# A change to a kernel

A Trainium2 kernel in raw Bass. Each change is traced through the code before it is run; then its result is given, and at the end why.

## The inputs

From the reference program:

~~~python
D_MODEL = 1024
BATCH = 1
SEQ = 128
DEPTH = 2
DEC_BATCH = 1
DEC_SEQ = 256
PAST_LEN = 128
GRID_W = 64
Q_BLOCK = 128
EPS = 1e-6
ROPE_THETA = 10000.0
N_EVEN = (DEPTH + 1) // 2
N_ODD = DEPTH // 2
N_MOD = 6
HY_DIM = D_MODEL // 2
HY_ORDER = 2
FILT_EMB = 33
FILT_BANDS = (FILT_EMB - 1) // 2
FILT_HIDDEN = 64
HY_MIN_DECAY = math.log(1e-2) / 1.5
HY_MAX_DECAY = math.log(1e-2) / 0.3
GQA_HEADS = 8
GQA_KV_HEADS = 2
GQA_HEAD_DIM = 64
GQA_Q = GQA_HEADS * GQA_HEAD_DIM
GQA_KV = GQA_KV_HEADS * GQA_HEAD_DIM
EVEN_IN = (HY_ORDER + 1) * HY_DIM + GQA_Q + 2 * GQA_KV
EVEN_OUT = HY_DIM + GQA_Q
MLA_HEADS = 16
MLA_NOPE_DIM = 64
MLA_ROPE_DIM = 32
MLA_QK_DIM = MLA_NOPE_DIM + MLA_ROPE_DIM
MLA_V_DIM = 64
MLA_Q_RANK = 256
MLA_KV_RANK = 128
ODD_IN = MLA_Q_RANK + MLA_KV_RANK + MLA_ROPE_DIM
ODD_OUT = MLA_HEADS * MLA_V_DIM
N_EXPERTS = 16
N_GROUPS = 4
EXPERTS_PER_GROUP = N_EXPERTS // N_GROUPS
TOP_K = 2
D_EXPERT = 256
~~~

The reference program's inputs, by name, type and shape:

~~~text
x_prompt: float32 [1, 128, 1024]
x_sample: float32 [1, 256, 1024]
cache_gqa_k: float32 [1, 1, 128, 2, 64]
cache_gqa_v: float32 [1, 1, 128, 2, 64]
cache_mla_ckv: float32 [1, 1, 128, 128]
cache_mla_krope: float32 [1, 1, 128, 32]
c: float32 [1, 1024]
c_ctx: float32 [1024]
norm_mix: float32 [2, 1024]
norm_ffn: float32 [2, 1024]
w_mod: float32 [2, 1024, 6144]
b_mod: float32 [2, 6144]
ev_w_in: float32 [1, 1024, 2304]
ev_conv_w: float32 [1, 3, 1536]
ev_conv_b: float32 [1, 1536]
ev_filt_w1: float32 [1, 33, 64]
ev_filt_b1: float32 [1, 64]
ev_filt_w2: float32 [1, 64, 64]
ev_filt_b2: float32 [1, 64]
ev_filt_w3: float32 [1, 64, 2048]
ev_filt_b3: float32 [1, 2048]
ev_filt_freq: float32 [1, 64]
ev_hy_bias: float32 [1, 2, 512]
ev_q_norm: float32 [1, 64]
ev_k_norm: float32 [1, 64]
ev_w_out: float32 [1, 1024, 1024]
od_w_in: float32 [1, 1024, 416]
od_q_lora_norm: float32 [1, 256]
od_kv_lora_norm: float32 [1, 128]
od_w_uq: float32 [1, 256, 1536]
od_w_ukv: float32 [1, 128, 2048]
od_q_norm: float32 [1, 96]
od_k_norm: float32 [1, 96]
od_w_out: float32 [1, 1024, 1024]
router_w: float32 [1024, 16]
router_bias: float32 [16]
moe_w_gate: float32 [2, 16, 1024, 256]
moe_w_up: float32 [2, 16, 1024, 256]
moe_w_down: float32 [2, 16, 256, 1024]
~~~

## The kernel

This version passes the check below. Parts that the changes do not touch are left out, as marked.

~~~python
import math
from contextlib import ExitStack
import numpy as np
import concourse.bass as bass
from concourse import mybir
F32 = mybir.dt.float32
ALU = mybir.AluOpType
ACT = mybir.ActivationFunctionType
AXX = mybir.AxisListType.X
P = 128
D = 1024
KT = D // P
NPR, NSA, PAST = 128, 256, 128
T = NPR + NSA
NT = T // P
GRP = [0, 1, 1]
EPS = 1e-6
HY = D // 2
NCH = HY // P
HID, EMB = 64, 33
QH, KVH, HD = 8, 2, 64
MH, NOPE, ROPE, VD = 16, 64, 32, 64
# ... lines 23 to 25 left out
HG = 4
NE, DE, NG, EPG = 16, 256, 4, 4
GRID_W = 64
RING = 9
PIECE = 2048
HALF = 64
NPAIR = NE // 2
# ... lines 33 to 38 stand in the diff
ROUNDER = 1.5 * 2.0**23
SIN_MAX = 3.1415925
SH1, SC1, G1, SH2, SC2, G2 = range(6)
def halves(*vectors):
    return [(l, v, half) for l, v in vectors for half in range(2)]
# ... lines 44 to 56 left out
XT_BANKS, GU_BANKS, MT_BANKS, Y_BANKS = (0, 1), (2, 3), (4, 5), (6, 7)
def shape_constants():
# ... lines 59 to 61 left out
    c["slots"] = np.tile(np.arange(P), (P, 1))
# ... lines 63 to 78 left out
    cp, sp = odd_dft(NPR)
# ... lines 80 to 83 left out
    zs, ds = [], []
# ... lines 85 to 95 left out
        half, npair = width // 2, width // 4
# ... lines 97 to 111 left out
        self.turn = 0
# ... lines 113 to 126 left out
def build_step(nc, d, o):
# ... lines 128 to 130 left out
    NHG = MH // HG
    B = Banks()
    BANK_S, BANK_PT, BANK_O, BANK_M = [0, 1], [2, 3], [4, 5], [6, 7]
    def mod_stage(where, i, banks=None):
# ... lines 135 to 138 left out
        if 1 <= i <= len(chunks):
            l, v, half = chunks[i - 1]
            turn = banks and [banks[(i - 1) % 2], banks[i % 2]]
# ... lines 142 to 195 left out
    for g in range(NHG):
# ... lines 197 to 203 left out
        B.stage(f"mPT{g}", len(units_mla), BANK_PT)
        B.stage(f"mO{g}", NT, BANK_O)
        for (group, _), i in MLA_AT.items():
            if group == g:
                mod_stage("mla", i, BANK_M)
# ... lines 209 to 215 stand in the diff
    def mod_pieces(where):
        for l, v, half in CHUNKS[where]:
            c0 = v * D + half * 512
            for kh in range(2):
                w = d["w_mod"][l].rearrange("(p j) n -> p j n", j=KT)
                piece(f"mod{l}.{v}.{half}.{kh}", w[:, 4 * kh:4 * kh + 4, c0:c0 + 512], 4, 512)
    def out_pieces(l, w):
        w = w.rearrange("(j p) n -> p j n", p=P)
        for half in range(2):
            for kh in range(2):
                piece(f"out{l}.{half}.{kh}", w[:, 4 * kh:4 * kh + 4, half * 512:half * 512 + 512], 4, 512)
# ... lines 227 to 240 stand in the diff
    for q in (6, 7, 8, 0, 1, 2, 3, 4, 5):
        piece(f"in0.{q}", ev_in[:, :, 256 * q:256 * q + 256], KT, 256)
    mod_pieces("gqa")
    out_pieces(0, d["ev_w_out"][0])
    moe_pieces(0)
    od_in = d["od_w_in"][0].rearrange("(p j) n -> p j n", j=KT)
    for kh in range(2):
# ... lines 248 to 252 left out
    for i, entry in enumerate(pieces):
        filled_so_far[i % RING] += 16 * len(entry)
        goal.append(filled_so_far[i % RING])
    with ExitStack() as ctx:
        def sb(name, *shape):
            return ctx.enter_context(nc.sbuf_tensor(name, list(shape), F32))
        def sem(name):
            return ctx.enter_context(nc.semaphore(name))
# ... lines 261 to 265 left out
        ident = sb("ident", P, P)
# ... lines 267 to 275 left out
        routw = sb("routw", P, KT, NE)
        routb = sb("routb", P, NE)
        rank_e = sb("rank_e", P, NE)
        ssq = sb("ssq", P, 4, NT)
        gates = sb("gates", P, NT, 2)
        ids = sb("ids", P, NT)
# ... lines 282 to 288 stand in the diff
        negmax = sb("negmax", P, len(units_gqa))
        psumexp = sb("psumexp", P, len(units_gqa))
        rinv = sb("rinv", P, QH)
        ropeq = sb("ropeq", P, 2, 2, HD)
# ... lines 293 to 298 left out
        arena = sb("arena", P, 20224)
        h_rows = [nc.dram_tensor(f"h_rows{l}", [T, D], F32, kind="Internal").ap() for l in range(2)]
        y_rows = nc.dram_tensor("y_rows", [NROWS, D], F32, kind="Internal").ap()
        def view(off, *shape, parts=P):
            n = int(np.prod(shape))
            v = arena[0:parts, off:off + n]
            if len(shape) == 2:
                return v.rearrange("p (a b) -> p a b", b=shape[1])
            if len(shape) == 3:
                return v.rearrange("p (a b c) -> p a b c", b=shape[1], c=shape[2])
# ... lines 309 to 326 stand in the diff
        dfts = view(11264, 4, 2, NSA)
        uT = view(13312, 3 * NCH, T)
        qkv = view(17920, NT, QH * HD + 2 * KVH * HD)
        filt = view(6144, NT, 2, HY)
# ... lines 331 to 342 left out
        tmpa = view(16384, HY)
        tmpb = view(16896, HY)
# ... lines 345 to 373 left out
        mprobsT = view(11456, 2, 3, P)
        msq = view(12224, NT + 1, HG, QK)
        mrb = view(13760, 2, HG, ROPE)
        mtok = xn
# ... lines 378 to 385 stand in the diff
        filled = [sem(f"filled{b}") for b in range(8)]
        drained = [sem(f"drained{b}") for b in range(8)]
        piece_full = [sem(f"piece_full{s}") for s in range(RING)]
        piece_used = sem("piece_used")
        in_cond, in_x, in_mod, in_filt, in_filt3, in_dft, in_conv, in_attn, in_mla, in_mla_w = (
            sem(n) for n in ("in_cond", "in_x", "in_mod", "in_filt", "in_filt3", "in_dft", "in_conv", "in_attn", "in_mla", "in_mla_w"))
        cond_zero, cond_ready = sem("cond_zero"), sem("cond_ready")
        ones_set = sem("ones_set")
        modrow_used = sem("modrow_used")
        moda_ready = sem("moda_ready")
        squares = sem("squares")
        meansq = sem("meansq")
        rootsq = sem("rootsq")
        xn_ready = sem("xn_ready")
        sin_arg, sin_done = sem("sin_arg"), sem("sin_done")
        esq_ready, eroot, escale_ready = sem("esq_ready"), sem("eroot"), sem("escale_ready")
        sum_ready, esq_used = sem("sum_ready"), sem("esq_used")
        spec_done = sem("spec_done")
        conv_copied, conv_done = sem("conv_copied"), sem("conv_done")
        y_ready = sem("y_ready")
        qsq_ready, qvar, qroot, qk_ready = sem("qsq_ready"), sem("qvar"), sem("qroot"), sem("qk_ready")
        negmax_ready = sem("negmax_ready")
        inv_root, qk_turned = sem("inv_root"), sem("qk_turned")
        pv_done = sem("pv_done")
        x_mixed = sem("x_mixed")
        x_done = sem("x_done")
        score_ready = sem("score_ready")
        gates_ready = sem("gates_ready")
        in_route = sem("in_route")
# ... lines 415 to 421 stand in the diff
        xt_full = [per_layer("xt_full_a"), per_layer("xt_full_d")]
        xt_read = [per_layer("xt_read_a"), per_layer("xt_read_d")]
        gu_full, silu_ready, mid_ready = per_layer("gu_full"), per_layer("silu_ready"), per_layer("mid_ready")
        mt_full, mt_read = per_layer("mt_full"), per_layer("mt_read")
        y_full = per_layer("y_full")
        y_read = [per_layer("y_read_a"), per_layer("y_read_d")]
        y_stored = [per_layer("y_stored_even"), per_layer("y_stored_odd")]
        y_back = [sem(f"y_back{t}") for t in range(NT)]
        lora_sq, lora_var, lora_root, lora_ready = sem("lora_sq"), sem("lora_var"), sem("lora_root"), sem("lora_ready")
        stored = sem("stored")
        def blocks_of(eng, l):
            eng.wait_ge(plan_ready[l], 1)
            return eng.value_load(meta[0:1, l, 0:1], min_val=1, max_val=NOVER)
        def ring_view(i, shape, off=0):
# ... lines 436 to 442 left out
        def drained_wait(eng, stage, i=0):
            b, n = B[stage, i]
            eng.wait_ge(drained[b], n + 1)
        def drain_inc(ins, stage, i=0):
            ins.then_inc(drained[B[stage, i][0]], 1)
# ... lines 448 to 458 left out
        def mla_turn(eng, g, step, scr):
            nq, nkk = NT * HG, (NT + 1) * HG
            flat = lambda a: a.rearrange("p t h e -> p (t h) e")
            which, part = divmod(step - 4, 4)
# ... lines 463 to 470 left out
        def load(eng, s, dst, src):
            eng.dma_start(dst, src).then_inc(s, 16)
# ... lines 473 to 476 left out
        block = ctx.enter_context(nc.Block())
        @block.sync
        def _(sp):
            def send(i, entry):
                if i >= RING:
# ... lines 482 to 487 stand in the diff
                    expert = sp.value_load(meta[0:1, l, bass.ds(b + 1, 1)], min_val=0, max_val=NE - 1)
                    for kh in range(2):
# ... lines 490 to 501 stand in the diff
                    sp.wait_ge(x_done, NT)
                    for j in range(2):
                        load(sp, in_mla_w, w_q[:, j, :], d["od_w_uq"][0, j * P:(j + 1) * P, :])
                    load(sp, in_mla_w, w_kv, d["od_w_ukv"][0])
                if i == 0:
                    load(sp, in_filt3, w3[0:HID, :, :], d["ev_filt_w3"][0].rearrange("k (a b) -> k a b", b=HY))
# ... lines 508 to 521 left out
        def _(pool):
# ... lines 523 to 533 left out
            pool.dma_start(y_rows[NMAIN:NROWS, :], d["zero_row"].partition_broadcast(NROWS - NMAIN)).then_inc(rows_zeroed, 16)
            pool.dma_start(st_k[0, 0].rearrange("t h e -> t (h e)"), qkv[:, 0, QH * HD:QH * HD + KVH * HD]).then_inc(stored, 16)
            pool.dma_start(st_v[0, 0].rearrange("t h e -> t (h e)"), qkv[:, 0, QH * HD + KVH * HD:]).then_inc(stored, 16)
            for l in range(2):
                for i in range(6):
                    drained_wait(pool, f"hT{l}.1", i)
                load(pool, in_route, before, d["before"])
                load(pool, in_route, slots, d["slots"])
                load(pool, in_route, ids[:, :], d["ids"])
# ... lines 543 to 573 stand in the diff
                pool.drain()
                pool.wait_ge(y_stored[1][l], 16 * (NPAIR // 2))
                for t in range(NT):
                    for s in range(2):
                        pool.indirect_dma_start(y_of[s][:, t, :], None, y_rows, bass.IndirectOffsetOnAxis(ap=rows_out[:, 2 * t + s:2 * t + s + 1], axis=0)).then_inc(
                            y_back[t], 16)
                pool.wait_ge(x_done, NT * (l + 1))
                if l == 1:
                    break
                load(pool, in_mla, ckv_c, d["cache_mla_ckv"][0, 0])
# ... lines 584 to 604 left out
        def _(pe):
# ... lines 606 to 612 left out
            def weights(name, shape):
                i = at[name]
                pe.wait_ge(piece_full[i % RING], goal[i])
                return ring_view(i, shape)
            due = [0, piece_used]
            def piece_end(count=1):
                due[0] += count
# ... lines 620 to 625 left out
            def turn(out, src):
                mm = pe.transpose(out, src, ident[:, :])
                if due[0]:
                    mm.then_inc(due[1], due[0])
                    due[:] = [0, piece_used]
                return mm
            def mod_step(where, i):
# ... lines 633 to 652 left out
                if 1 <= i <= len(chunks):
                    l, v, half = chunks[i - 1]
                    row = modrow_of(where, i - 1)
                    drained_wait(pe, f"mod{l}.{v}.{half}")
# ... lines 657 to 693 left out
            def attention(tag, units, heads_n, lhs_q, rhs_k, v_of):
# ... lines 695 to 700 left out
                for i in range(n + 3):
                    if 2 <= i <= n + 1:
# ... lines 703 to 705 left out
                        drained_wait(pe, S, j)
# ... lines 707 to 715 left out
                    if i >= 3:
                        j = i - 3
                        t, h = units[j]
                        drained_wait(pe, PT, j)
# ... lines 720 to 734 left out
            def experts(l):
                nb = blocks_of(pe, l)
# ... lines 737 to 739 left out
                def turn_in(src, n):
                    for half in range(2):
                        if n is not None:
                            pe.wait_ge(xt_read[half][l], n)
                        for q in range(4):
                            mm = pe.transpose(ps[XT_BANKS[half]][:, q * P:(q + 1) * P], src[:, (4 * half + q) * P:(4 * half + q + 1) * P], ident[:, :])
                        mm.then_inc(xt_full[half][l], 1)
                def gate_up(kh, bank, xT, w):
                    for q in range(4):
                        k = 4 * kh + q
                        for f in range(2):
                            mm = product(bank[HALF * f:HALF * f + HALF, 0:2 * P].rearrange("p (a b) -> p a b", a=2), xT[:, k, :], w[:, :, q, P * f:P * f + P],
                                         start=k == 0, stop=k == KT - 1)
                    return mm
                def turn_mid(e, n):
                    pe.wait_ge(mid_ready[l], n)
                    mm = pe.transpose(ps[MT_BANKS[e % 2]][:, 0:P], mid[:, e % 2, :], ident[:, :])
                    mm.then_inc(mt_full[l], 1)
                def down(e, w, first_inc=None):
                    for ft in range(2):
# ... lines 760 to 786 stand in the diff
                    turn_mid(e, e + 1)
                def main_down(e):
                    pe.wait_ge(mt_read[l], e + 1)
# ... lines 790 to 830 stand in the diff
                for i in range(6):
                    drained_wait(pe, f"hT{l}.1", i)
                bank = claim(f"routerT{l}")
                for k in range(KT):
                    mm = product(bank[0:NE, 0:T], routw[:, k, :], hT[:, k, :], start=k == 0, stop=k == KT - 1)
                fill_inc(mm, f"routerT{l}")
                drained_wait(pe, f"routerT{l}")
# ... lines 838 to 920 left out
            for i in range(6):
                drained_wait(pe, "hT0.0", i)
# ... lines 923 to 942 left out
            for part, stage in enumerate(("vtok", "x1tok")):
                pe.wait_ge(conv_done, NCH * (part + 1))
# ... lines 945 to 949 left out
            for od in range(2):
                if od == 0:
                    for t in range(NT):
                        drained_wait(pe, "vtok", t)
                else:
                    for t in range(NT):
                        drained_wait(pe, "inv0", t)
# ... lines 957 to 1078 left out
            for g in range(NHG):
# ... lines 1080 to 1093 left out
                for t in range(NT):
                    drained_wait(pe, f"mqT{g}", t)
                for t in range(NT + 1):
                    drained_wait(pe, f"mkT{g}", t)
                if g + 1 < NHG:
                    project(g + 1)
                for t in range(NT + 1):
                    drained_wait(pe, f"mv{g}", t)
# ... lines 1102 to 1104 left out
            for g in range(NHG):
                for t in range(NT):
                    drained_wait(pe, f"mO{g}", t)
# ... lines 1108 to 1113 left out
            for i in range(2 * NT):
                drained_wait(pe, "moT", i)
# ... lines 1116 to 1118 left out
        def _(act):
# ... lines 1120 to 1143 left out
            def copy_out(stage, i, dst, src, **kw):
                filled_wait(act, stage, i)
                drain_inc(act.activation(dst, src, kw.pop("func", ACT.Copy), **kw), stage, i)
# ... lines 1147 to 1165 left out
            def modulate(l, which):
                act.wait_ge(moda_ready, MODA_ORDER.index((l, which)) + 1)
                sh = 0 if which == 0 else 3
                for i in range(0, 6, 2):
# ... lines 1170 to 1176 left out
                    drain_inc(ins, f"hT{l}.{which}", i)
# ... lines 1178 to 1180 left out
            def attention(tag, units):
# ... lines 1182 to 1184 left out
                for i, (t, h) in enumerate(units):
# ... lines 1186 to 1192 left out
                    drain_inc(ins, S, i)
# ... lines 1194 to 1199 left out
            def experts(l):
                nb = blocks_of(act, l)
                def rows_copy(dst, rows):
                    act.activation(dst, ps[XT_BANKS[0]][:, :].rearrange("p (a b) -> p a b", b=P)[:, :, 0:rows], ACT.Copy).then_inc(xt_read[0][l], 1)
                def silu(e):
# ... lines 1205 to 1212 stand in the diff
                        act.wait_ge(y_full[l], e - 1)
                    turned(e)
                def main_result(e):
                    c, row = e // 2, HALF * (e % 2)
# ... lines 1217 to 1223 stand in the diff
                    if e:
                        main_turned(e - 1)
                    act.wait_ge(gu_full[l], e + 1)
# ... lines 1227 to 1233 stand in the diff
                    if e:
# ... lines 1235 to 1252 stand in the diff
                copy_out(f"routerT{l}", 0, modrow[0:NE, 0:T], bank_of(f"routerT{l}")[0:NE, 0:T], func=ACT.Sigmoid)
                for i in range(6):
                    t, q = i // 2, i % 2
                    copy_out(f"htok{l}", i, htok[:, t, q * 512:q * 512 + 512], bank_of(f"htok{l}", i)[:, :])
                for i in range(3):
# ... lines 1258 to 1294 left out
            for m in range(3 * NCH):
                bank = filled_wait(act, "uT", m)
                act.activation(uc[:, m, :], bank[:, 0:T], ACT.Identity, bias=convT[:, 3, m:m + 1], scale=convT[:, 1, m:m + 1])
                drain_inc(act.activation(uT[:, m, :], bank[:, 0:T], ACT.Copy), "uT", m)
# ... lines 1299 to 1355 left out
        def _(dve):
            def settle():
                dve.drain()
            def bank_of(stage, i=0):
                return ps[B[stage, i][0]]
            def mod_step(where, i):
# ... lines 1362 to 1367 left out
                drain_inc(dve.tensor_tensor(modT[rows, l, v, :, :], bank[rows, 0:2 * KT].rearrange("p (a b) -> p a b", b=2),
# ... lines 1369 to 1378 left out
            def norm_tile(s, t):
                dve.wait_ge(squares, s * NT + t + 1)
                r = ssq[:, s, t:t + 1]
                dve.tensor_scalar(r, r, 1.0 / D, EPS, ALU.mult, ALU.add).then_inc(meansq, 1)
# ... lines 1383 to 1389 left out
            def modulate(l, which):
                settle()
                sh = 0 if which == 0 else 3
                for i in range(1, 6, 2):
# ... lines 1394 to 1400 left out
                    drain_inc(ins, f"hT{l}.{which}", i)
            def attention(tag, units, heads, o_dst):
# ... lines 1403 to 1406 left out
                for i in range(n + 3):
                    if 2 <= i <= n + 1:
# ... lines 1409 to 1418 left out
                        drain_inc(dve.tensor_copy(pT[:, j % 2, :, :].rearrange("p a b -> p (a b)")[:, 0:nk], bank[:, 0:nk]), PT, j)
# ... lines 1420 to 1431 left out
                    if i >= 3 and units[i - 3][1] == heads - 1:
# ... lines 1433 to 1436 left out
                        ins = dve.tensor_tensor(o_dst(t), bank[:, 0:heads * HD].rearrange("p (h e) -> p h e", e=HD),
                                                rinv[:, 0:heads].unsqueeze(2).broadcast_to([P, heads, HD]), ALU.mult)
                        drain_inc(ins, O, t)
            def mla_norm(g, step):
# ... lines 1441 to 1444 left out
                if step == 0:
                    for t in range(NT):
                        drained_wait(dve, f"mq{g}", t)
# ... lines 1448 to 1453 left out
                elif step == 2:
                    for t in range(NT + 1):
                        drained_wait(dve, f"mk{g}", t)
# ... lines 1457 to 1469 left out
            def out_projection(l):
                for half in range(2):
                    cols = slice(half * 512, half * 512 + 512)
                    for t in range(NT):
                        i = half * NT + t
                        if i == 0:
                            for h2 in range(2):
                                for c in range(2):
                                    drained_wait(dve, f"modsel{l}.{G1}.{h2}", c)
                        bank = filled_wait(dve, f"out{l}", i)
                        tmp = tmpa if i % 2 == 0 else tmpb
                        drain_inc(dve.tensor_tensor(tmp, bank[:, :], gb[:, GRP[t], cols], ALU.mult), f"out{l}", i)
                        settle()
                        dve.tensor_tensor(x[:, t, cols], x[:, t, cols], tmp, ALU.add).then_inc(x_mixed, 1)
                        if half == 1:
                            norm_tile(2 * l + 1, t)
            def route(l):
                col = lambda i, n: sml[:, i, 0:n]
# ... lines 1488 to 1494 left out
                drain_inc(dve.tensor_copy(scores, bank[:, 0:NT * NE]), f"router{l}")
# ... lines 1496 to 1538 left out
            def make_plan(l):
# ... lines 1540 to 1559 left out
                drain_inc(dve.tensor_copy(plan[:, 64:128], bank[:, 0:64]), f"rank{l}")
# ... lines 1561 to 1586 left out
                dve.tensor_copy(meta[0:1, l, 1:2 + NOVER], plan[0:1, 640:640 + NOVER + 1]).then_inc(plan_ready[l], 1)
# ... lines 1588 to 1608 left out
                for i in range(2 * NT):
                    t = i // 2
                    dve.tensor_scalar(hit[:, i, :], slots, place[:, i:i + 1], None, ALU.is_equal)
                    dve.tensor_scalar(plan[:, 256 + 8 * i:264 + 8 * i], slots[:, 0:NPAIR], block[:, i:i + 1], ids[:, t:t + 1], ALU.is_equal, ALU.mult)
                    dve.tensor_scalar(hit_over[:, i, :], slots[:, 0:HALF], place_o[:, i:i + 1], None, ALU.is_equal)
                    ins = dve.tensor_scalar(plan[:, 304 + 16 * i:304 + 16 * i + NOVER], slots[:, 0:NOVER], block_o[:, i:i + 1], ids[:, t:t + 1], ALU.is_equal, ALU.mult)
# ... lines 1615 to 1622 stand in the diff
                def rows_copy(dst, rows):
                    dve.tensor_copy(dst, ps[XT_BANKS[1]][:, :].rearrange("p (a b) -> p a b", b=P)[:, :, 0:rows]).then_inc(xt_read[1][l], 1)
                def middle(e):
                    dve.tensor_tensor(mid[:, e % 2, :], sil[:, e % 2, :], ps[GU_BANKS[e % 2]][:, P:2 * P], ALU.mult).then_inc(mid_ready[l], 1)
                def result(dst, e):
                    dve.tensor_copy(dst, ps[Y_BANKS[e % 2]][HALF:P, :]).then_inc(y_read[1][l], 1)
                def main_result(e):
                    c, row = e // 2, HALF * (e % 2)
                    dve.wait_ge(y_full[l], e + 1)
                    if c >= 2:
                        dve.wait_ge(y_stored[c % 2][l], 16 * (c // 2))
                    result(ysb[row:row + HALF, c % 2, 512:], e)
                dve.wait_ge(xt_full[1][l], 1)
                rows_copy(xgT[:, 0, 4:8, :], P)
                for e in range(NE):
                    dve.wait_ge(silu_ready[l], e + 1)
# ... lines 1639 to 1645 stand in the diff
                    if e:
# ... lines 1647 to 1658 stand in the diff
                for h2 in range(2):
                    for c in range(2):
                        drained_wait(dve, f"modsel{l}.{G2}.{h2}", c)
                for t in range(NT):
                    dve.wait_ge(y_back[t], 32 * (l + 1))
                    ya, yb = y_of[0][:, t, :], y_of[1][:, t, :]
                    dve.tensor_scalar(ya, ya, gates[:, t, 0:1], None, ALU.mult)
# ... lines 1666 to 1672 left out
            def moe(l):
# ... lines 1674 to 1688 left out
            for i in range(2):
                bank = filled_wait(dve, f"filt{i + 1}")
                drain_inc(dve.tensor_scalar(hid, bank[0:HID, 0:T], filtc[:, i:i + 1], filtc[:, 2:3], ALU.add, ALU.mult), f"filt{i + 1}")
# ... lines 1692 to 1702 left out
            for od in range(2):
                for t in range(NT):
                    for r in range(2):
                        bank = filled_wait(dve, f"filt3.{od}", 2 * t + r)
                        drain_inc(dve.tensor_tensor(filt[:, t, r, :], bank[:, :], decay[:, t, :], ALU.mult), f"filt3.{od}", 2 * t + r)
# ... lines 1708 to 1719 left out
                for g in range(2):
                    bank = filled_wait(dve, f"energy{od}", g)
                    drain_inc(dve.tensor_scalar(esc[:, g, :], bank[:, :], 0.5, EPS, ALU.mult, ALU.add), f"energy{od}", g)
# ... lines 1723 to 1730 left out
                for i in range(2 * NT):
                    ft, r = i // 2, i % 2
                    bank = filled_wait(dve, f"spec{od}", i)
                    ins = dve.tensor_tensor(H[:, od, r, ft, :], bank[:, :], esc[:, GRP[ft], :], ALU.mult)
                    drain_inc(ins, f"spec{od}", i)
# ... lines 1736 to 1739 left out
                if od == 0:
# ... lines 1741 to 1744 left out
                    drain_inc(ins, "convT")
# ... lines 1746 to 1749 left out
            for t in range(NT):
                for q in range(3):
                    drained_wait(dve, *(("qkv", q * NT + t) if q < 2 else ("qkv2", t)))
# ... lines 1753 to 1761 left out
            for t in range(NT):
# ... lines 1763 to 1766 left out
                ins = dve.tensor_tensor(v[:, QH:QKH, :], v[:, QH:QKH, :], qkgain[:, 1, :].unsqueeze(1).broadcast_to([P, KVH, HD]), ALU.mult)
# ... lines 1768 to 1771 left out
            for m in range(3 * NCH):
                drained_wait(dve, "uT", m)
# ... lines 1774 to 1777 left out
                for a, b in ((0, NPR), (NPR, T)):
                    ins = dve.scalar_tensor_tensor(out=uc[:, m, a:b - 1], in0=uT[:, m, a + 1:b], scalar=convT[:, 2, m:m + 1],
                                                   in1=uc[:, m, a:b - 1], op0=ALU.mult, op1=ALU.add)
                ins.then_inc(conv_done, 1)
            for od in range(2):
                for ft in range(NT):
                    Hr, Hi = H[:, od, 0, ft, :], H[:, od, 1, ft, :]
                    settle()
                    bank = filled_wait(dve, f"fwd{od}", 2 * ft)
                    dve.tensor_tensor(Y[:, ft, 0, :], bank[:, :], Hr, ALU.mult)
                    drain_inc(dve.tensor_tensor(Y[:, ft, 1, :], bank[:, :], Hi, ALU.mult), f"fwd{od}", 2 * ft)
                    bank = filled_wait(dve, f"fwd{od}", 2 * ft + 1)
                    dve.tensor_tensor(tmpa, bank[:, :], Hi, ALU.mult)
                    drain_inc(dve.tensor_tensor(tmpb, bank[:, :], Hr, ALU.mult), f"fwd{od}", 2 * ft + 1)
                    settle()
                    dve.tensor_tensor(Y[:, ft, 0, :], Y[:, ft, 0, :], tmpa, ALU.subtract)
                    dve.tensor_tensor(Y[:, ft, 1, :], Y[:, ft, 1, :], tmpb, ALU.add).then_inc(y_ready, 1)
                if od == 0:
                    for t in range(NT):
                        drained_wait(dve, "x1tok", t)
                        bank = filled_wait(dve, "inv0", t)
                        drain_inc(dve.tensor_tensor(vtok[:, t, :], bank[:, :], x1tok[:, t, :], ALU.mult), "inv0", t)
                else:
                    for c in range(NCH):
                        bank = filled_wait(dve, "inv1", c)
                        drain_inc(dve.tensor_tensor(hT[:, c, :], bank[:, 0:T], uc[:, 2 * NCH + c, :], ALU.mult), "inv1", c)
# ... lines 1804 to 1818 left out
            for t in range(NT):
                for c0, c1, i in ((0, QR, t), (QR, QR + KVR, NT + t)):
                    ins = dve.scalar_tensor_tensor(out=um[:, t, c0:c1], in0=um[:, t, c0:c1], scalar=statA[:, 1, i:i + 1],
# ... lines 1822 to 1844 left out
~~~

## The check

Each version is built for the chip and then run in the instruction-level simulator with its race detector on. The run must end, and the outputs must be finite and agree with the reference within bounds. A version can fail by a data race, a semaphore race, a deadlock, NaN or inf, wrong values, a read of memory that it has not written, or a refusal by the build. The simulator fills memory that was never written with NaN and refuses most reads of bytes that still belong to an earlier tile.

## Change 1, to the kernel above

~~~diff
--- before.py
+++ after.py
@@ -33,6 +33,8 @@
 NOVER = 11
 NMAIN = NE * HALF
 NROWS = NMAIN + NOVER * HALF
+EARLY = [(0, 0), (0, 1), (1, 0), (1, 1), (0, 2)]
+OVER_SLOT = (0, 1, 4)
 TWO_PI_A = 6.28125
 TWO_PI_B = float(np.float32(np.round((2 * math.pi - TWO_PI_A) * 2**20) / 2**20))
 TWO_PI_C = float(2 * math.pi - TWO_PI_A - TWO_PI_B)
@@ -209,7 +211,7 @@
     B.stage("moT", 2 * NT)
     B.stage("out1", 2 * NT)
     moe_stage(1)
-    pieces, at = [], {}
+    pieces, at, early = [], {}, {}
     def piece(name, src, *shape):
         at[name] = len(pieces)
         pieces.append([(src, 0, shape)])
@@ -227,14 +229,18 @@
     def moe_pieces(l):
         mod_pieces(f"ffn{l}")
         gate, up = (d[w][l].rearrange("e (p j) n -> e p j n", j=KT) for w in ("moe_w_gate", "moe_w_up"))
-        for e in range(NE + 1):
-            if e < NE:
-                for kh in range(2):
-                    k = slice(4 * kh, 4 * kh + 4)
-                    at[f"gu{l}.{e}.{kh}"] = len(pieces)
-                    pieces.append([(gate[e, :, k, :], 0, (4, DE)), (up[e, :, k, :], 4 * DE, (4, DE))])
-            if e:
-                piece(f"down{l}.{e - 1}", d["moe_w_down"][l, e - 1].rearrange("(j p) n -> p j n", p=P), 2, D)
+        at[f"moe{l}"] = len(pieces)
+        def part(e, kind):
+            if kind == 2:
+                return [(d["moe_w_down"][l, e].rearrange("(j p) n -> p j n", p=P), 0, (2, D))]
+            k = slice(4 * kind, 4 * kind + 4)
+            return [(gate[e, :, k, :], 0, (4, DE)), (up[e, :, k, :], 4 * DE, (4, DE))]
+        early[l] = [part(e, kind) for e, kind in EARLY]
+        order = [(e, kind) for n in range(NE + 1) for e, kind in ((n, 0), (n, 1), (n - 1, 2))]
+        for e, kind in order:
+            if 0 <= e < NE and (e, kind) not in EARLY:
+                at[f"w{l}.{e}.{kind}"] = len(pieces)
+                pieces.append(part(e, kind))
         at[f"after{l}"] = len(pieces)
     mod_pieces("start")
     ev_in = d["ev_w_in"][0].rearrange("(p j) n -> p j n", j=KT)
@@ -282,7 +288,7 @@
         pool_mark = sb("pool_mark", 1, 2)
         meta = ctx.enter_context(nc.sbuf_tensor("meta", [1, 2, 2 + NOVER], mybir.dt.int32))
         rows_in = ctx.enter_context(nc.sbuf_tensor("rows_in", [P, NPAIR], mybir.dt.int32))
-        rows_over = ctx.enter_context(nc.sbuf_tensor("rows_over", [P, NOVER], mybir.dt.int32))
+        rows_over = ctx.enter_context(nc.sbuf_tensor("rows_over", [P, NOVER + 1], mybir.dt.int32))
         row_now = ctx.enter_context(nc.sbuf_tensor("row_now", [P, 1], mybir.dt.int32))
         rows_out = ctx.enter_context(nc.sbuf_tensor("rows_out", [P, 2 * NT], mybir.dt.int32))
         statA = sb("statA", P, 2, 40)
@@ -309,18 +315,17 @@
             if len(shape) == 4:
                 return v.rearrange("p (a b c e) -> p a b c e", b=shape[1], c=shape[2], e=shape[3])
             return v
-        xg = view(0, 2, D)
-        xgT = view(2048, 2, KT, P)
-        sil = view(4096, 2, P)
-        mid = view(4352, 2, P)
-        midT = view(4608, 2, P)
-        ysb = view(4864, 2, D)
-        over_w = view(7168, 3, PIECE)
-        before, slots, onesr = (view(13312 + P * i, P) for i in range(3))
-        sml = view(13696, 8, 72)
-        plan = view(14272, 768)
-        hit = view(15040, 2 * NT, P)
-        hit_over = view(15808, 2 * NT, HALF)
+        xgT = view(0, 2, KT, P)
+        sil = view(2048, 2, P)
+        mid = view(2304, 2, P)
+        midT = view(2560, 2, P)
+        ysb = view(2816, 2, D)
+        before, onesr, slots = view(4864, P), view(4992, P), view(19968, P)
+        sml = view(5120, 8, 72)
+        plan = view(5696, 768)
+        hit = view(6464, 2 * NT, P)
+        hit_over = view(7232, 2 * NT, HALF)
+        early_w = view(7680, len(EARLY), PIECE)
         H = view(0, 2, 2, NT, HY)
         uc = view(6144, 3 * NCH, T)
         dftp = view(10752, 4, NPR)
@@ -378,8 +383,10 @@
         junk = view(12300, NT, QR + KVR)
         htok = xn
         y_of = [xn, hT[:, :, :].rearrange("p a b -> p (a b)").rearrange("p (a b) -> p a b", b=D)]
+        xg = [y_of[1][:, t, :] for t in range(NT)] + [htok[:, t, :] for t in range(NT)] + [y_of[1][:, t, :] for t in range(2)]
+        xg_over = y_of[1][:, 2, :]
         other_row = {"start": hT[:, :, :].rearrange("p a b -> p (a b)")[:, 0:512], "gqa": view(6144, 512),
-                     "ffn0": view(19000, 512), "mla": view(19508, 512), "ffn1": view(19000, 512)}
+                     "ffn0": view(19456, 512), "mla": view(19508, 512), "ffn1": view(19456, 512)}
         def modrow_of(where, i):
             return modrow[:, :] if i % 2 == 0 else other_row[where]
         ps = [ctx.enter_context(nc.psum_tensor(f"ps{b}", [P, 512], F32)) for b in range(8)]
@@ -415,7 +422,9 @@
         per_layer = lambda name: [sem(f"{name}{l}") for l in range(2)]
         plan_sums, plan_ready, hit_ready, rows_ready = per_layer("plan_sums"), per_layer("plan_ready"), per_layer("hit_ready"), per_layer("rows_ready")
         h_stored, rows_zeroed = sem("h_stored"), sem("rows_zeroed")
-        gathered = [per_layer("gathered_even"), per_layer("gathered_odd")]
+        gathered = [sem(f"gathered{c}") for c in range(NPAIR)]
+        early_full = [sem(f"early_full{i}") for i in range(len(EARLY))]
+        over_done = per_layer("over_done")
         over_gathered, row_ready = per_layer("over_gathered"), per_layer("row_ready")
         over_full = [per_layer(f"over_full{k}") for k in "ABC"]
         over_free = [per_layer(f"over_free{k}") for k in "AB"]
@@ -482,6 +491,18 @@
                     sp.wait_ge(piece_used, i - RING + 1)
                 for src, off, shape in entry:
                     sp.dma_start(ring_view(i, shape, off), src).then_inc(piece_full[i % RING], 16)
+            def send_early(l):
+                if l == 0:
+                    for c in range(NCH):
+                        drained_wait(sp, "inv1", c)
+                else:
+                    for t in range(NT):
+                        drained_wait(sp, f"mO{NHG - 1}", t)
+                for k, entry in enumerate(early[l]):
+                    for src, off, shape in entry:
+                        n = shape[0] * shape[1]
+                        dst = early_w[:, k, off:off + n].rearrange("p (a b) -> p a b", b=shape[1])
+                        sp.dma_start(dst, src).then_inc(early_full[k], 16)
             def send_over(l):
                 nb = blocks_of(sp, l)
                 with sp.Fori(0, nb) as b:
@@ -490,12 +511,15 @@
                         sp.wait_ge(over_free[kh][l], b + 1)
                         for w, which in enumerate(("moe_w_gate", "moe_w_up")):
                             src = d[which][l][bass.ds(expert, 1), :, :].rearrange("e (p j) n -> p (e j) n", j=KT)[:, 4 * kh:4 * kh + 4, :]
-                            dst = over_w[:, kh, 4 * DE * w:4 * DE * (w + 1)].rearrange("p (j n) -> p j n", n=DE)
+                            dst = early_w[:, OVER_SLOT[kh], 4 * DE * w:4 * DE * (w + 1)].rearrange("p (j n) -> p j n", n=DE)
                             sp.dma_start(dst, src).then_inc(over_full[kh][l], 16)
-                    sp.wait_ge(y_full[l], b + NE)
+                    sp.wait_ge(over_done[l], b + 1)
                     src = d["moe_w_down"][l][bass.ds(expert, 1), :, :].rearrange("e (j p) n -> p (e j) n", p=P)
-                    sp.dma_start(over_w[:, 2, :].rearrange("p (j n) -> p j n", n=D), src).then_inc(over_full[2][l], 16)
+                    sp.dma_start(early_w[:, OVER_SLOT[2], :].rearrange("p (j n) -> p j n", n=D), src).then_inc(over_full[2][l], 16)
             for i, entry in enumerate(pieces):
+                for l in range(2):
+                    if i == at[f"moe{l}"]:
+                        send_early(l)
                 if i == at["after0"]:
                     send_over(0)
                 if i == at["after0"] + 8:
@@ -543,31 +567,28 @@
                 for i in range(6):
                     drained_wait(pool, f"htok{l}", i)
                 pool.dma_start(h_rows[l].rearrange("(t p) n -> p t n", p=P), htok[:, :, :]).then_inc(h_stored, 16)
-                nb = blocks_of(pool, l)
-                def gather(c):
-                    pool.indirect_dma_start(xg[:, c % 2, :], None, h_rows[l], bass.IndirectOffsetOnAxis(ap=rows_in[:, c:c + 1], axis=0)).then_inc(
-                        gathered[c % 2][l], 16)
                 pool.wait_ge(h_stored, 16 * (l + 1))
                 pool.wait_ge(rows_zeroed, 16)
                 pool.wait_ge(rows_ready[l], 1)
-                gather(0)
-                gather(1)
                 for c in range(NPAIR):
-                    if c + 2 < NPAIR:
-                        pool.wait_ge(xt_full[1][l], c + 1)
-                        gather(c + 2)
-                    for half in range(2):
-                        pool.wait_ge(y_read[half][l], 2 * c + 2)
-                    pool.dma_start(y_rows[P * c:P * c + P, :], ysb[:, c % 2, :]).then_inc(y_stored[c % 2][l], 16)
+                    if c >= 2 * NT:
+                        pool.wait_ge(xt_full[1][l], c - 2 * NT + 1)
+                    pool.indirect_dma_start(xg[c], None, h_rows[l], bass.IndirectOffsetOnAxis(ap=rows_in[:, c:c + 1], axis=0)).then_inc(
+                        gathered[c], 16)
+                drained_wait(pool, f"idx{l}")
+                pool.wait_ge(xt_full[1][l], 3)
+                pool.indirect_dma_start(xg_over, None, h_rows[l], bass.IndirectOffsetOnAxis(ap=rows_over[:, 0:1], axis=0)).then_inc(
+                    over_gathered[l], 16)
+                nb = blocks_of(pool, l)
                 with pool.Fori(0, nb) as b:
                     pool.wait_ge(row_ready[l], b + 1)
-                    pool.wait_ge(xt_full[1][l], b + NPAIR)
+                    pool.wait_ge(xt_full[1][l], b + (NPAIR + 1))
                     pool.tensor_tensor(pool_mark[:, :], pool_mark[:, :], pool_mark[:, :], ALU.mult)
                     pool.drain()
-                    pool.indirect_dma_start(xg[:, 0, :], None, h_rows[l], bass.IndirectOffsetOnAxis(ap=row_now[:, :], axis=0)).then_inc(
+                    pool.indirect_dma_start(xg_over, None, h_rows[l], bass.IndirectOffsetOnAxis(ap=row_now[:, :], axis=0)).then_inc(
                         over_gathered[l], 16)
-                    for half in range(2):
-                        pool.wait_ge(y_read[half][l], b + (NE + 1))
+                    pool.wait_ge(over_done[l], b + 2)
+                    pool.wait_ge(y_read[1][l], b + (NE + 1))
                     pool.dma_start(y_rows[bass.ds(b * HALF + NMAIN, HALF), :], ysb[0:HALF, 0, :]).then_inc(y_stored[0][l], 16)
                 pool.wait_ge(y_stored[0][l], nb * 16 + 16 * (NPAIR // 2))
                 pool.tensor_tensor(pool_mark[:, :], pool_mark[:, :], pool_mark[:, :], ALU.mult)
@@ -760,27 +781,38 @@
                         for half in range(2):
                             mm = product(ps[Y_BANKS[e % 2]][HALF * half:HALF * half + HALF, :], midT[:, e % 2, HALF * ft:HALF * ft + HALF],
                                          w[:, ft, 512 * half:512 * half + 512], start=ft == 0, stop=ft == 1)
-                            if ft == 0 and half == 0 and first_inc is not None:
+                            if ft == 0 and half == 1 and first_inc is not None:
                                 mm.then_inc(first_inc, 1)
                     return mm
                 def four(a):
                     return a.rearrange("p (w k n) -> p w k n", w=2, n=DE)
                 def main_turn(c):
-                    pe.wait_ge(gathered[c % 2][l], 16 * (c // 2 + 1))
-                    turn_in(xg[:, c % 2, :], c if c else None)
+                    if c < NPAIR:
+                        pe.wait_ge(gathered[c], 16 * (l + 1))
+                        turn_in(xg[c], c if c else None)
+                    else:
+                        pe.wait_ge(over_gathered[l], 16)
+                        turn_in(xg_over, c)
+                def expert_weights(e, kind, shape):
+                    if (e, kind) in EARLY:
+                        k = EARLY.index((e, kind))
+                        pe.wait_ge(early_full[k], (l + 1) * 16 * len(early[l][k]))
+                        return early_w[:, k, :].rearrange("p (a b) -> p a b", b=shape[1])
+                    return weights(f"w{l}.{e}.{kind}", shape)
                 def main_gate_up(e, kh):
                     if kh == 0:
                         for half in range(2):
                             pe.wait_ge(xt_read[half][l], e // 2 + 1)
                         if e >= 2:
                             pe.wait_ge(mid_ready[l], e - 1)
-                    w = four(weights(f"gu{l}.{e}.{kh}", (1, PIECE))[:, 0, :])
+                    w = four(expert_weights(e, kh, (1, PIECE))[:, 0, :])
                     mm = gate_up(kh, ps[GU_BANKS[e % 2]], xgT[:, e // 2 % 2, :, HALF * (e % 2):HALF * (e % 2) + HALF], w)
-                    if kh == 0:
+                    ringed = (e, kh) not in EARLY
+                    if kh:
+                        mm.then_inc(gu_full[l], 1)
+                        piece_end(int(ringed))
+                    elif ringed:
                         mm.then_inc(piece_used, 1)
-                    else:
-                        mm.then_inc(gu_full[l], 1)
-                        piece_end()
                 def main_mid(e):
                     if e >= 2:
                         pe.wait_ge(mt_read[l], e - 1)
@@ -790,41 +822,42 @@
                     if e >= 2:
                         for half in range(2):
                             pe.wait_ge(y_read[half][l], e - 1)
-                    mm = down(e, weights(f"down{l}.{e}", (2, D)))
+                    first_free = {1: over_free[0][l], 2: over_free[1][l], 3: over_done[l]}
+                    w = expert_weights(e, 2, (2, D))
+                    mm = down(e, w, first_free.get(e))
                     mm.then_inc(y_full[l], 1)
-                    piece_end()
-                for kind in range(2):
-                    turn(ps[XT_BANKS[0]][:, 0:P], ident[:, :]).then_inc(over_free[kind][l], 1)
+                    piece_end(int((e, 2) not in EARLY))
                 main_turn(0)
                 for e in range(NE):
                     main_gate_up(e, 0)
                     if e:
                         main_mid(e - 1)
                     main_gate_up(e, 1)
-                    if e % 2 == 0 and e // 2 + 1 < NPAIR:
+                    if e % 2 == 0:
                         main_turn(e // 2 + 1)
                     if e:
                         main_down(e - 1)
                 main_mid(NE - 1)
                 main_down(NE - 1)
                 turn(ps[MT_BANKS[0]][:, 0:P], ident[:, :])
+                pe.wait_ge(y_read[0][l], NE - 1)
                 with pe.Fori(0, nb) as b:
-                    pe.wait_ge(over_gathered[l], b * 16 + 16)
-                    turn_in(xg[:, 0, :], b + NPAIR)
                     for half in range(2):
                         pe.wait_ge(xt_read[half][l], b + (NPAIR + 1))
                     pe.wait_ge(mid_ready[l], b + NE)
                     for kh in range(2):
                         pe.wait_ge(over_full[kh][l], b * 32 + 32)
-                        mm = gate_up(kh, ps[GU_BANKS[0]], xgT[:, 0, :, 0:HALF], four(over_w[:, kh, :]))
+                        mm = gate_up(kh, ps[GU_BANKS[0]], xgT[:, 0, :, 0:HALF], four(early_w[:, OVER_SLOT[kh], :]))
                         mm.then_inc(gu_full[l] if kh else over_free[0][l], 1)
+                    pe.wait_ge(over_gathered[l], b * 16 + 32)
+                    turn_in(xg_over, None)
                     pe.wait_ge(mt_read[l], b + NE)
                     turn_mid(0, b + (NE + 1))
                     pe.wait_ge(mt_read[l], b + (NE + 1))
-                    for half in range(2):
-                        pe.wait_ge(y_read[half][l], b + NE)
+                    pe.wait_ge(over_done[l], b + 1)
+                    pe.wait_ge(y_read[1][l], b + NE)
                     pe.wait_ge(over_full[2][l], b * 16 + 16)
-                    mm = down(0, over_w[:, 2, :].rearrange("p (j n) -> p j n", n=D), over_free[1][l])
+                    mm = down(0, early_w[:, OVER_SLOT[2], :].rearrange("p (j n) -> p j n", n=D), over_free[1][l])
                     mm.then_inc(y_full[l], 1)
             def moe(l):
                 norm_transposes(l, 1)
@@ -1205,8 +1238,12 @@
                     act.activation(sil[:, e % 2, :], ps[GU_BANKS[e % 2]][:, 0:P], ACT.Silu).then_inc(silu_ready[l], 1)
                 def turned(e):
                     act.activation(midT[:, e % 2, :], ps[MT_BANKS[e % 2]][:, 0:P], ACT.Copy).then_inc(mt_read[l], 1)
-                def result(dst, e):
-                    act.activation(dst, ps[Y_BANKS[e % 2]][0:HALF, :], ACT.Copy).then_inc(y_read[0][l], 1)
+                def result(dst, e, done):
+                    act.activation(dst, ps[Y_BANKS[e % 2]][0:HALF, :], ACT.Copy).then_inc(done[l], 1)
+                def store(c):
+                    for half in range(2):
+                        act.wait_ge(y_read[half][l], 2 * c + 2)
+                    act.dma_start(y_rows[P * c:P * c + P, :], ysb[:, c % 2, :]).then_inc(y_stored[c % 2][l], 16)
                 def main_turned(e):
                     act.wait_ge(mt_full[l], e + 1)
                     if e >= 2:
@@ -1217,7 +1254,7 @@
                     act.wait_ge(y_full[l], e + 1)
                     if c >= 2:
                         act.wait_ge(y_stored[c % 2][l], 16 * (c // 2))
-                    result(ysb[row:row + HALF, c % 2, 0:512], e)
+                    result(ysb[row:row + HALF, c % 2, 0:512], e, y_read[0])
                 act.wait_ge(xt_full[0][l], 1)
                 rows_copy(xgT[:, 0, 0:4, :], P)
                 for e in range(NE):
@@ -1227,7 +1264,9 @@
                     if e >= 2:
                         act.wait_ge(mid_ready[l], e - 1)
                     silu(e)
-                    if e % 2 == 0 and e // 2 + 1 < NPAIR:
+                    if e % 2 and e >= 3:
+                        store((e - 3) // 2)
+                    if e % 2 == 0:
                         c = e // 2 + 1
                         act.wait_ge(xt_full[0][l], c + 1)
                         rows_copy(xgT[:, c % 2, 0:4, :], P)
@@ -1235,18 +1274,19 @@
                         main_result(e - 1)
                 main_turned(NE - 1)
                 main_result(NE - 1)
+                store(NPAIR - 1)
                 with act.Fori(0, nb) as b:
-                    act.wait_ge(xt_full[0][l], b + (NPAIR + 1))
-                    rows_copy(xgT[:, 0, 0:4, 0:HALF], HALF)
                     act.wait_ge(gu_full[l], b + (NE + 1))
                     act.wait_ge(mid_ready[l], b + NE)
                     silu(0)
+                    act.wait_ge(xt_full[0][l], b + (NPAIR + 2))
+                    rows_copy(xgT[:, 0, 0:4, 0:HALF], HALF)
                     act.wait_ge(mt_full[l], b + (NE + 1))
                     act.wait_ge(y_full[l], b + NE)
                     turned(0)
                     act.wait_ge(y_full[l], b + (NE + 1))
                     act.wait_ge(y_stored[0][l], b * 16 + 16 * (NPAIR // 2))
-                    result(ysb[0:HALF, 0, 0:512], 0)
+                    result(ysb[0:HALF, 0, 0:512], 0, over_done)
             def moe(l):
                 norm(l, 1, x_mixed, 2 * NT * (l + 1))
                 modulate(l, 1)
@@ -1615,8 +1655,9 @@
                 dve.drain().then_inc(hit_ready[l], 1)
                 bank = filled_wait(dve, f"idx{l}")
                 dve.tensor_copy(rows_in[:, :], bank[:, 0:NPAIR]).then_inc(rows_ready[l], 1)
-                dve.memset(rows_over[HALF:P, :], 0)
-                drain_inc(dve.tensor_copy(rows_over[0:HALF, :], bank[0:HALF, 16:16 + NOVER]), f"idx{l}")
+                dve.memset(rows_over[:, :], 0)
+                settle()
+                drain_inc(dve.tensor_copy(rows_over[0:HALF, 0:NOVER], bank[0:HALF, 16:16 + NOVER]), f"idx{l}")
                 settle()
             def experts(l):
                 nb = blocks_of(dve, l)
@@ -1639,7 +1680,7 @@
                     if e >= 2:
                         dve.wait_ge(mt_full[l], e - 1)
                     middle(e)
-                    if e % 2 == 0 and e // 2 + 1 < NPAIR:
+                    if e % 2 == 0:
                         c = e // 2 + 1
                         dve.wait_ge(xt_full[1][l], c + 1)
                         rows_copy(xgT[:, c % 2, 4:8, :], P)
@@ -1647,12 +1688,12 @@
                         main_result(e - 1)
                 main_result(NE - 1)
                 with dve.Fori(0, nb) as b:
-                    dve.tensor_copy(row_now[:, :], rows_over[:, bass.ds(b, 1)]).then_inc(row_ready[l], 1)
-                    dve.wait_ge(xt_full[1][l], b + (NPAIR + 1))
-                    rows_copy(xgT[:, 0, 4:8, 0:HALF], HALF)
+                    dve.tensor_copy(row_now[:, :], rows_over[:, bass.ds(b + 1, 1)]).then_inc(row_ready[l], 1)
                     dve.wait_ge(silu_ready[l], b + (NE + 1))
                     dve.wait_ge(mt_full[l], b + NE)
                     middle(0)
+                    dve.wait_ge(xt_full[1][l], b + (NPAIR + 2))
+                    rows_copy(xgT[:, 0, 4:8, 0:HALF], HALF)
                     dve.wait_ge(y_full[l], b + (NE + 1))
                     dve.wait_ge(y_stored[0][l], b * 16 + 16 * (NPAIR // 2))
                     result(ysb[0:HALF, 0, 512:], 0)
~~~

### Trace

1. Hunks in order.
   - Constants: EARLY (five weight parts) and OVER_SLOT (0, 1, 4).
   - Pieces: EARLY parts leave the ring, and `at["moe{l}"]` is new.
   - `rows_over` grows to 12 columns.
   - Arena: `over_w` is gone, MoE buffers are repacked, and `early_w = view(7680, 5, 2048)` is new. `xg` moves into `y_of`/`htok` tiles, and `other_row` for ffn0/ffn1 moves to 19456.
   - Semaphores: eight `gathered`, five `early_full`, and `over_done`.
   - SP: `send_early`; `send_over` targets early slots.
   - Pool: gathers run ahead; main stores are gone.
   - PE: early weights, a ninth turn-in, and a reordered overflow loop.
   - ACT: `store` and a reordered overflow loop.
   - DVE: whole `rows_over` memset, a ninth rows_copy, and a reordered overflow loop.

2. Piece order. n=0 gives (0,0), (0,1) and (-1,2); n=1 gives (1,0), (1,1), (0,2). The first five real parts are EARLY. The first ringed part is (2,0), then (2,1), (1,2), and the last is (15,2). PE main order is gate_up(e,0), gate_up(e,1), down(e-1), the same order. For e=0 and 1, `ringed` is False and `piece_end(0)` adds nothing, so piece_used counts agree.

3. Gathers. `xg` has 3+3+2 = 8 entries. Gathers 0..2 write tiles 0..2 of hT, and 3..5 write htok after `wait_ge(h_stored, 16 * (l + 1))`. Gather 6 waits xt_full[1] at 1 and gather 7 at 2, after tiles 0 and 1 were transposed. The over gather waits 3, so tile 2 has been read. `gathered[c]` reaches 16 then 32, matching `16 * (l + 1)`. Can routing still read hT? `rows_ready` comes from the end of the plan, behind the router result on DVE, and the htok transposes are drained. These reuses are ordered.

4. The ninth turn. At e=14, main_turn(8) waits over_gathered 16 and xt_read 8. ACT and DVE copy into xgT slot 0 after seeing expert 14's gate result, so experts 12 and 13, which used slot 0, are finished. Overflow b=0 waits xt_read 9, the value this copy gives. PE then waits over_gathered 32. Pool issues that second gather after xt_full[1] reaches 9. ACT and DVE wait xt_full 10 for the next rows. The counts fit for b=0, and b=1 advances the xt_read and xt_full counts by one and over_gathered by 16.

5. row_now. Trip b=0 copies column 1; column 0 belongs to the prefetched gather. The next rewrite follows DVE's `wait_ge(xt_full[1][l], b + (NPAIR + 2))`, which proves the previous gather landed. Largest index: b=10 reads column 11, inside 12 and zeroed by the memset. `settle()` stands between that memset and the overlapping copy.

6. Overflow weights. down(1) gives over_free[0], down(2) over_free[1], down(3) over_done. Slots 0 and 1 were last read by expert 0's gate, slot 4 by down(0). PE matmuls complete in program order, so the first overflow loads are ordered. Later, over_free[0] rises on the kh=0 matmul, over_free[1] in down, and over_done on ACT's result. Slot 4 for b=1 waits over_done 2, after trip 0's down. PE's y wait for b=0 is `y_read[0]` at 15, covering result 14, the last reader of Y bank 6. y_read[1] at 16 covers the DVE side.

7. Stores. ACT waits both halves at 2c+2 before `act.dma_start`. At e=3 store(0) waits y_read 2, and results 0 and 1 were issued by e=2. ysb reuse at c=2 waits y_stored[0] 16, given by store(0). store(7) follows main_result(15). DVE waits for that store before its overflow result. No cycle appears.

8. New early_w addresses. Columns are 7680..17920. Slot 0 is 7680..9728, slot 1 9728..11776, slot 2 11776..13824, slot 3 13824..15872, slot 4 15872..17920. Within MoE, `hit_over` ends at 7232 + 6*64 = 7616, below 7680. `slots` is 19968..20096 and the mod row 19456..19968; both are clear. The question is what else is live in 7680..17920 when `send_early` runs, since it runs before MoE.

9. For l=0 the wait is inv1 drained. Of the printed views, uc (6144..10752), dfts (11264..13312) and uT (13312..17920) have had their hyena uses. But `tmpa = view(16384, HY)` is 16384..16896 and `tmpb` is 16896..17408. Both lie inside slot 4. They are not only hyena scratch: `out_projection(l)` has `tmp = tmpa if i % 2 == 0 else tmpb`, writes tmp, settles, and reads it into x. That comes after inv1 for l=0 and after the last mO for l=1.

10. Does something else hold SP back until out_projection ends? The only other brake is `sp.wait_ge(piece_used, i - RING + 1)`. For the piece just before moe0 this needs piece_used at moe0-9. The number of ffn0 mod pieces is in lines left out, so out0 pieces may or may not be covered. Even their use by PE would not show that DVE has read tmp. Layer 0 stays undecided here.

11. Layer 1. Pieces before moe1 are out1 (four), then the ffn1 mod pieces. CHUNKS is left out. Layer 1's shift and scale vectors must be ready before modulate(1,1), so G2 is the likely content of ffn1: two chunks, four pieces. Then the last send before moe1 needs piece_used at moe1-9, while out1 starts at moe1-8. No out1 piece need have been used. The remaining wait is `drained_wait(sp, f"mO{NHG - 1}", t)`, which is met before DVE starts out_projection(1).

12. Is the order closed from the other side, with slot 4's DMA finished before tmp is written? out_projection waits only for its PSUM fill. PE fills it from out1 pieces, with their own piece_full semaphores; early_full[4] is first waited in main_down(0). DVE therefore writes and reads 16384..17408 while SP's DMA of expert 0's down weights writes 15872..17920. If the DMA lands first, tmp overwrites weights; if it lands between, x takes weights. Nothing orders the two.

13. The old `over_w` was 7168..13312, clear of tmpa, and its loads came after the main pieces. The overlap is new. No printed line rebinds tmpa or tmpb; a rebinding in omitted lines cannot be checked.

14. Weighing. The gather, overflow and semaphore counts close. Slot 4 of early_w against tmpa/tmpb does not: in layer 1 certainly if ffn1 is short, and possibly already in layer 0. The access pair is unordered on every schedule and the race detector is on, so the race should be reported before any output comparison. The forecast is a data race in the arena.

Verdict before the run: it fails with a data race (chance of passing: 13 in 100).

### Result

The version failed with a data race.

~~~text
RaceCondition: Single-core race (core 0)
WRITE(arena) without proper synchronization with prior op WRITE(arena) that updates early_full4 to 16, but this WRITE only waited on early_full4 >= 0. The prior op is SDMA packets on HWDGE queue of SP (qSPDynamicHW) engines 0,1,2,3,4,5,6,7,8,9,10,11,12,13,14,15 (#60 on engine 0).
Prior Instruction I-154 :  SP DMACopy out=[dt.float32@arena_set+15872:[[20224, 128], [1024, 2], [1, 1024]]] in=[dt.float32@in_moe_w_down_dram_set:[[1024, 128], [131072, 2], [1, 1024]]] queue=qSPDynamicHW mode=Copy oob_is_err=True cce_op=AluOpType.bypass single_packet=False ant_dge_precooked=True  update:S[early_full4]+=16
Current Instruction I-6521 : DVE TensorTensor wait:S[filled6]>=24 out=[dt.float32@arena_set+16384:[[20224, 128], [1, 512]]] in=[dt.float32@ps6_set:[[512, 128], [1, 512]], dt.float32@gb_set:[[2048, 128], [1, 512]]] op=AluOpType.mult  update:S[drained6]++1
~~~

## Trying a fix

Step 9 names this overlap. The write at 16384 with `gb` is `tmpa` in `out_projection(0)`; the prior write at 15872 is slot 4's down weights, and `early_full4` at 16 marks layer 0, which step 10 left open. `send_early` must wait for the last read of tmpa and tmpb, in both layers.

~~~diff
--- before.py
+++ after.py
@@ -499,4 +499,5 @@
                     for t in range(NT):
                         drained_wait(sp, f"mO{NHG - 1}", t)
+                sp.wait_ge(x_mixed, 2 * NT * (l + 1))
                 for k, entry in enumerate(early[l]):
                     for src, off, shape in entry:
~~~

Each layer adds 2 * NT to `x_mixed`, the count ACT's norm already waits for, and each increment sits on the add that reads tmp. All out pieces precede `at[f"moe{l}"]`, so SP's wait should close no cycle. The early loads still precede the experts. The risk is a second overlap with a left-out arena view used by norm or routing, or with a store of layer 1 still reading the arena; that weighs moderately. Chance of passing: 72 in 100.

The patched version stopped with an error in the simulator.

~~~text
RuntimeError: Attempt to update semaphore #232 y_stored_even0 in software dma but it must start at 0 and instead its value is 64
~~~

### A second try, on top of the first

The first try's fault is gone from the message, and another that it hid now shows. The message refuses a software DMA's update of `y_stored_even0`, which must start at 0 but holds 64. Change 1 moved the main stores from Pool to ACT: `store(c)` for c = 0, 2, 4, 6 gives four times 16, hence 64. The overflow store stayed on Pool, a software DMA, with `then_inc(y_stored[0][l], 16)`. A semaphore raised by ACT's hardware-queue DMAs is then first used by a software DMA. The Trainium skill, "DMA: Bandwidth & Descriptors", asks for a dedicated semaphore at 0 on first use. The overflow stores need their own one per layer, waited for beside the main count by ACT, DVE and Pool. `y_stored[1]` is raised by ACT alone; the printed gathers use Pool alone.

~~~diff
--- before.py
+++ after.py
@@ -436,4 +436,5 @@
         y_read = [per_layer("y_read_a"), per_layer("y_read_d")]
         y_stored = [per_layer("y_stored_even"), per_layer("y_stored_odd")]
+        over_stored = per_layer("over_stored")
         y_back = [sem(f"y_back{t}") for t in range(NT)]
         lora_sq, lora_var, lora_root, lora_ready = sem("lora_sq"), sem("lora_var"), sem("lora_root"), sem("lora_ready")
@@ -591,6 +592,7 @@
                     pool.wait_ge(over_done[l], b + 2)
                     pool.wait_ge(y_read[1][l], b + (NE + 1))
-                    pool.dma_start(y_rows[bass.ds(b * HALF + NMAIN, HALF), :], ysb[0:HALF, 0, :]).then_inc(y_stored[0][l], 16)
-                pool.wait_ge(y_stored[0][l], nb * 16 + 16 * (NPAIR // 2))
+                    pool.dma_start(y_rows[bass.ds(b * HALF + NMAIN, HALF), :], ysb[0:HALF, 0, :]).then_inc(over_stored[l], 16)
+                pool.wait_ge(over_stored[l], nb * 16)
+                pool.wait_ge(y_stored[0][l], 16 * (NPAIR // 2))
                 pool.tensor_tensor(pool_mark[:, :], pool_mark[:, :], pool_mark[:, :], ALU.mult)
                 pool.drain()
@@ -1287,5 +1289,6 @@
                     turned(0)
                     act.wait_ge(y_full[l], b + (NE + 1))
-                    act.wait_ge(y_stored[0][l], b * 16 + 16 * (NPAIR // 2))
+                    act.wait_ge(y_stored[0][l], 16 * (NPAIR // 2))
+                    act.wait_ge(over_stored[l], b * 16)
                     result(ysb[0:HALF, 0, 0:512], 0, over_done)
             def moe(l):
@@ -1697,5 +1700,6 @@
                     rows_copy(xgT[:, 0, 4:8, 0:HALF], HALF)
                     dve.wait_ge(y_full[l], b + (NE + 1))
-                    dve.wait_ge(y_stored[0][l], b * 16 + 16 * (NPAIR // 2))
+                    dve.wait_ge(y_stored[0][l], 16 * (NPAIR // 2))
+                    dve.wait_ge(over_stored[l], b * 16)
                     result(ysb[0:HALF, 0, 512:], 0)
                 for h2 in range(2):
~~~

`y_stored[0][l]` ends at 64, raised by ACT only, and `over_stored[l]` starts at 0 and gains 16 a trip from Pool. At trip b the two waits cover the last main store from slot 0 and all b earlier overflow stores, as the sum did. Two more semaphores are taken; the refused one is number 232, so 256 should suffice. The overflow loop and layer 1 have still to run, where a further race could show. Chance of passing: 70 in 100.

The patched version passed the check.

The run confirms both patches together in the simulator; the patched version was not run on a chip. The two patches mend the two faults, but the first adds more order than needed: `send_early` holds back all five parts in both layers, though only slot 4 meets `tmpa` and `tmpb`. It gives up the overlap of the early loads with the output projection. A wait before slot 4 alone could keep part of it, if no arena view in the left-out lines meets slots 0 to 3 in that time; the printed lines cannot show this. No run tested that, nor the second patch alone.

## Why change 1 failed

The rule for the first fault is in the code and the message: a write by one engine to bytes that another engine's DMA writes needs a wait between the two. The Trainium skill adds that engines are unsynchronized and that a DMA's data has landed only at its full semaphore count. A chip would be harmed too: `tmp` can overwrite weights, or weights can enter `x`. Before the change the same `tmp` line was safe, because `over_w` ended at 13312 and was loaded after the main pieces.

The rule for the second fault is in the simulator's message: a semaphore that a software DMA raises must be at 0 when the first such DMA uses it. What a chip would do with the mixed semaphore was not run. Before the change Pool issued both the main and the overflow stores, so `y_stored[0]` was never raised by a DMA from ACT before Pool used it. A matching total does not help: the sum of main and overflow stores still came out right, and the update was refused all the same. Separate semaphores keep both counts and let each kind of DMA own its own.

The trace in hindsight. The forecast of a data race was right. Step 9 decided it, with step 12 giving the missing order.

False steps:
- Step 7, "DVE waits for that store": `store(7)` raises `y_stored[1]`. DVE waits for `y_stored[0]` >= 64, filled by stores 0, 2, 4 and 6.
- Step 12, "waits only for its PSUM fill": at `i == 0` it also waits for four `modsel` drains. None of them orders SP's load.

Step 10 left layer 0 undecided; the result settles it as racing. Step 11 rested on the left-out `CHUNKS` and a guess of four ffn1 pieces; the layer 1 race was never seen in a run, though it is likely. The patched version orders both layers.

Step 14, "The gather, overflow and semaphore counts close", missed the second fault. The totals do close, but step 7 followed the main stores, which the change moved to ACT, without asking who else raises `y_stored[0]`; Pool's overflow store does. The race stopped the first run before that point.

To carry over. When a load is moved ahead of the phase that uses it and its buffer is repacked in a shared arena, compare its byte range with every scratch view still used between the load's wait and its first reader, including scratch named for an earlier phase. When a store moves to another engine, check every other DMA that raises its semaphore, and not the total alone.
